# A change to a kernel

A Trainium2 kernel in raw Bass. Each change is traced through the code before it is run; then its result is given, and at the end why.

## The inputs

From the reference program:

~~~python
D_MODEL = 1024
BATCH = 1
SEQ = 256
DEPTH = 2
GROUP_WIDTH = D_MODEL // 2
D_MIX = 3 * GROUP_WIDTH
ATTN_HEADS = 4
ATTN_HEAD_DIM = GROUP_WIDTH // (2 * ATTN_HEADS)
Q_BLOCK = 128
SSD_HEAD_DIM = 64
SSD_HEADS = GROUP_WIDTH // SSD_HEAD_DIM
SSD_GROUPS = 2
SSD_STATE = 128
SSD_CONV = 4
SSD_CHUNK = 128
SSD_XBC = GROUP_WIDTH + 2 * SSD_GROUPS * SSD_STATE
SC_WIDTH = GROUP_WIDTH
SC_CONV = 3
D_FF = 2816
N_EXPERTS = 8
TOP_K = 2
D_FF_EXPERT = 3584
MOE_BLOCK = 256
EPS = 1e-6
QK_WIDTH = ATTN_HEADS * 2 * ATTN_HEAD_DIM
IN_WIDTHS = (QK_WIDTH, QK_WIDTH, ATTN_HEADS * 2 * ATTN_HEAD_DIM,
             GROUP_WIDTH, SSD_XBC, SSD_HEADS,
             SC_WIDTH, SC_WIDTH, SC_WIDTH)
IN_COLS = sum(IN_WIDTHS)
IN_SPLITS = tuple(int(v) for v in np.cumsum(IN_WIDTHS)[:-1])
kernel_name = 'hymba_style_diffattn_ssd_shortconv_moe'
~~~

The reference program's inputs, by name, type and shape:

~~~text
x: float32 [1, 256, 1024]
c: float32 [1, 1024]
w_mod: float32 [2, 1024, 6144]
b_mod: float32 [2, 6144]
norm_mix_pre: float32 [2, 1024]
norm_mix_post: float32 [2, 1024]
norm_ffn_pre: float32 [2, 1024]
norm_ffn_post: float32 [2, 1024]
w_in: float32 [2, 1024, 4616]
w_out: float32 [2, 1536, 1024]
lambda_qk: float32 [2, 4, 64]
attn_subln: float32 [2, 128]
ssd_conv_w: float32 [2, 4, 1024]
ssd_conv_b: float32 [2, 1024]
ssd_dt_bias: float32 [2, 8]
ssd_a_log: float32 [2, 8]
ssd_d: float32 [2, 8]
ssd_norm: float32 [2, 512]
sconv_w: float32 [2, 3, 512]
ffn_w1: float32 [1, 1024, 2816]
ffn_w3: float32 [1, 1024, 2816]
ffn_w2: float32 [1, 2816, 1024]
moe_router: float32 [1, 1024, 8]
moe_w1: float32 [1, 8, 1024, 3584]
moe_w3: float32 [1, 8, 1024, 3584]
moe_w2: float32 [1, 8, 3584, 1024]
~~~

## The kernel

This version passes the check below. Parts that the changes do not touch are left out, as marked.

~~~python
import math
from contextlib import ExitStack
import concourse.bass as bass
from concourse import mybir
ALU = mybir.AluOpType
ACT = mybir.ActivationFunctionType
AX = mybir.AxisListType
F32 = mybir.dt.float32
F32R = mybir.dt.float32r
I32 = mybir.dt.int32
U32 = mybir.dt.uint32
P = 128
EPS = 1e-6
NEG = -1e30
D = 1024
SEQ = 256
DEPTH = 2
GW = D // 2
HEADS = 4
HD = GW // (2 * HEADS)
SH, SP_, SG, SN = 8, 64, 2, 128
XBC = GW + 2 * SG * SN
SCONV, CCONV = 3, 4
FF = 2816
NE = 8
FE = 3584
KT = D // P
TT = SEQ // P
NM = 6 * KT
OFF = dict(q=0, k=GW, v=2 * GW, z=3 * GW, xbc=4 * GW, dt=4 * GW + XBC)
OFF["gb"] = OFF["dt"] + SH
OFF["gc"] = OFF["gb"] + GW
OFF["u"] = OFF["gc"] + GW
SLOT = 2048
RING = 6
STAGES = 2
JSTAGES = 3
FCH = 512
NCH = FE // FCH
JOB_SLOTS = NCH * 6
EXTRA = 3
NJOB = NE + EXTRA
NQ = FF // 256
NMOD = NM // 2
FIRST_MOD = 2 * KT // 2
OUTS = [("xbc", 0), ("xbc", 1), ("xbc", 2), ("xbc", 3), ("q", 0), ("q", 1), ("k", 0), ("k", 1),
        ("v", 0), ("v", 1), ("gc", 0), ("gc", 1), ("u", 0), ("u", 1), ("gb", 0), ("gb", 1),
        ("z", 0), ("z", 1)]
NOUT = len(OUTS)
TOKEN_MAJOR = ("v", "z")
WOUT_ORDER = [4, 5, 2, 3, 0, 1]
NU = HEADS * TT
AFTER_OUT = {
# ... lines 54 to 65 left out
def schedule():
    s = []
    staged = [DEPTH * (NOUT + len(WOUT_ORDER)) + 3 * NQ]
    def split(l=0):
        if staged[0]:
            staged[0] -= 1
            s.append(("split", l, 0))
    def mods(l, a, b):
        for i in range(a, b):
            s.append(("mod", l, i))
            s.append(("modcol", l, i))
    mods(0, 0, FIRST_MOD)
    s.append(("modfin", 0, 0))
    split()
    split()
    for l in range(DEPTH):
        s.append(("norm", l, 0))
        m = FIRST_MOD
        for i in range(NOUT):
            s.append(("out", l, i))
            split(l)
            if FIRST_MOD < m <= NMOD:
                s.append(("modcol", l, m - 1))
            if m < NMOD:
                s.append(("mod", l, m))
            m += 1
            s.extend((name, l, j) for name, j in AFTER_OUT.get(i, []))
        s.append(("modfin", l, 1))
        for n in range(len(WOUT_ORDER)):
            if n == 1:
                s.append(("pv", l, 7))
                s.append(("ssdT", l, 0))
            if n == 3:
                s.append(("attn", l, 0))
            if n == 4:
                s.append(("grow", l, 0))
            s.append(("wout", l, n))
            split(l)
        s.append(("post", l, 0))
        s.append(("norm", l, 1))
        s.append(("grow", l, 1))
        if l == 0:
            for q in range(NQ + 1):
                if q < NQ:
                    s.append(("up", l, q))
                    split(l)
                    s.append(("gate", l, q))
                    split(l)
                if q:
                    s.append(("down", l, q - 1))
                    split(l)
                if q and q <= FIRST_MOD:
                    mods(1, q - 1, q)
            s.append(("modfin", 1, 0))
            s.append(("post", l, 1))
    return s
RMS = ["pre_mix", "ssd", "attn", "post_mix", "pre_ffn", "post_ffn"]
RMS_OF = dict(pre_mix=D, ssd=GW // SG, attn=2 * HD, post_mix=D, pre_ffn=D, post_ffn=D)
def lam_init(layer):
    return 0.8 - 0.6 * math.exp(-0.3 * layer)
def build(nc, x, c, w_mod, b_mod, norm_mix_pre, norm_mix_post, norm_ffn_pre, norm_ffn_post,
          w_in, w_out, lambda_qk, attn_subln, ssd_conv_w, ssd_conv_b, ssd_dt_bias,
          ssd_a_log, ssd_d, ssd_norm, sconv_w, ffn_w1, ffn_w3, ffn_w2,
          moe_router, moe_w1, moe_w3, moe_w2, out):
    def k_rows(w, k0, nk, col, n):
        return w.rearrange("(t p) n -> p t n", p=P)[:, k0:k0 + nk, col:col + n]
    def out_slot(l, i):
        kind, half = OUTS[i]
        if kind in TOKEN_MAJOR:
            return k_rows(w_in[l], half * 4, 4, OFF[kind], 512)
        return k_rows(w_in[l], 0, KT, OFF[kind] + 256 * half, 256)
    SCHED = schedule()
    of_step = {"out": out_slot,
# ... lines 139 to 143 left out
    ND = len(staged_src)
# ... lines 145 to 153 left out
    NS = len(stream)
    stream_of = [n for n, (is_mod, _, _) in enumerate(stream) if not is_mod]
    stream_of_mod = [n for n, (is_mod, _, _) in enumerate(stream) if is_mod]
    assert n_st == ND and not any(m for m, _, _ in stream[-RING:])
    JOB = []
    for _ch in range(NCH + 1):
        if _ch < NCH:
            JOB += [("w1", _ch, 0), ("w1", _ch, 1), ("w3", _ch, 0), ("w3", _ch, 1)]
        if _ch:
            JOB += [("w2", _ch - 1, 0), ("w2", _ch - 1, 1)]
    assert len(JOB) == JOB_SLOTS and JOB_SLOTS % RING == 0 and JOB_SLOTS % JSTAGES == 0
    w1_v = moe_w1[0].rearrange("e (t p) n -> e p t n", p=P)
    w3_v = moe_w3[0].rearrange("e (t p) n -> e p t n", p=P)
    w2_v = moe_w2[0].rearrange("e (t p) n -> e p t n", p=P)
    def job_source(e, kind, ch, half):
        if kind == "w2":
            return w2_v[bass.ds(e, 1), :, ch * 4 + half * 2:ch * 4 + half * 2 + 2, :].rearrange("e p t n -> (e p) t n")
        v = w1_v if kind == "w1" else w3_v
        return v[bass.ds(e, 1), :, half * 4:half * 4 + 4, ch * FCH:(ch + 1) * FCH].rearrange("e p t n -> (e p) t n")
    with ExitStack() as ctx:
        def sb(name, shape, dt=F32, stack=ctx):
            return stack.enter_context(nc.sbuf_tensor(name, shape, dt))
        def sem(name):
            return ctx.enter_context(nc.semaphore(name))
        ring = sb("weight_ring", [P, RING, SLOT])
        st_hi = [sb(f"stage_hi{i}", [P, SLOT], F32R) for i in range(STAGES)]
        st_lo = [sb(f"stage_lo{i}", [P, SLOT], F32R) for i in range(STAGES)]
        x_tok = sb("x_tok", [P, TT, D])
        xn = sb("xn", [P, TT, D])
        h_hi = sb("h_hi", [P, KT, SEQ], F32R)
        h_lo = sb("h_lo", [P, KT, SEQ], F32R)
        qk = sb("qk", [P, KT, SEQ])
        praw = sb("praw", [P, 3, P])
        pcol = sb("pcol", [P, 3 * P])
        gate_row = sb("gate_row", [P, D])
        modc = sb("modc", [P, DEPTH, NM])
# ... lines 190 to 193 left out
        c_act = sb("c_act", [P, KT])
        ident = sb("ident", [P, P])
        ones = sb("ones", [P, P])
        upper = sb("upper", [P, P])
# ... lines 198 to 220 left out
        PADX = CCONV - 1
        PADU = SCONV - 1
# ... lines 223 to 251 left out
        mixer.close()
        dense = ExitStack()
        m = lambda name, shape, dt=F32: sb(name, shape, dt, dense)
        f_silu = m("f_silu", [P, 2, SEQ])
        f_act = m("f_act", [P, 2, SEQ])
        f_hi = m("f_hi", [P, 2, 2, SEQ], F32R)
        f_lo = m("f_lo", [P, 2, 2, SEQ], F32R)
        dense.close()
        m = sb
        jst_hi = st_hi + [m("stage_hi2", [P, SLOT], F32R)]
        jst_lo = st_lo + [m("stage_lo2", [P, SLOT], F32R)]
        y_moe = m("y_moe", [P, TT, D])
        xe_hi = m("xe_hi", [P, KT, P], F32R)
        xe_lo = m("xe_lo", [P, KT, P], F32R)
        m_silu = m("m_silu", [P, FCH])
        m_act = m("m_act", [P, 2, FCH])
        a_hi = m("a_hi", [P, 4, P], F32R)
        a_lo = m("a_lo", [P, 4, P], F32R)
        y_e = m("y_e", [P, D])
        sel = m("sel", [P, TT, P], F32R)
# ... lines 272 to 285 left out
        ps = ctx.enter_context(nc.psum_tensor("ps", [P, 8, 512], F32))
        def pair(b):
            return ps[:, b:b + 2, :].rearrange("p b n -> p (b n)")
        def mod_bank(l, i):
            return 3 if l and i < FIRST_MOD else 2
        SSDB = 3
        DTC, ACC, ALC, CBC = 0, 16, 32, 256
        UPB, GATEB, TPB, YB = 0, 1, 2, 4
        FREE = [3, 6, 7, 3]
        landed = [sem(f"weights_landed{i}") for i in range(RING)]
        hi_ready = sem("hi_ready")
        lo_ready = sem("lo_ready")
        st_used = sem("st_used")
        macc_ready = sem("macc_ready")
# ... lines 300 to 375 left out
        gat_done = sem("gat_done")
        xh_ready = sem("xh_ready")
        xl_ready = sem("xl_ready")
        sgt_done = sem("sgt_done")
        sgt_ready = sem("sgt_ready")
# ... lines 381 to 383 left out
        m_ac = sem("m_ac")
        m_tp = sem("m_tp")
# ... lines 386 to 389 left out
        sca_done = sem("sca_done")
# ... lines 391 to 393 left out
        def rq(l, name):
            return l * len(RMS) + RMS.index(name)
        def col(tile, row):
            return pcol[:, tile * P + row:tile * P + row + 1]
        def cols(tile, row, n):
            return pcol[:, tile * P + row:tile * P + row + n]
        ROW_BMOD = 8
        GAIN = {"pre_mix": 0, "post_mix": 16, "pre_ffn": 32, "post_ffn": 48}
        ROW_CW = 64
        ROW_CB, ROW_SW, ROW_SN, ROW_AS = 0, 16, 40, 48
        DT_BIAS, A_LOG, D_SKIP = range(3)
        NOUT_Z = OUTS.index(("z", 1)) + 1
        NOUT_V = OUTS.index(("v", 1)) + 1
        NOUT_GB = OUTS.index(("gb", 1)) + 1
        @block.sync
        def _(sp):
            sp.dma_start(x_tok[:], x.rearrange("b (t p) d -> p (b t) d", p=P)).then_inc(x_landed, 16)
            for n, (_, _, src) in enumerate(stream):
                if n >= RING:
                    was_mod, i, _ = stream[n - RING]
                    sp.wait_ge(macc_ready if was_mod else lo_ready, i + 1)
                sp.dma_start(ring[:, n % RING, :].rearrange("p (a b) -> p a b", a=src.shape[1]),
                             src).then_inc(landed[n % RING], 16)
            def load_expert(job, e):
                for i, (kind, ch, half) in enumerate(JOB):
                    s = (NS + i) % RING
                    sp.wait_ge(lo_ready, job * JOB_SLOTS + (ND + i - RING + 1))
                    src = job_source(e, kind, ch, half)
                    sp.dma_start(ring[:, s, :].rearrange("p (a b) -> p a b", a=src.shape[1]),
                                 src).then_inc(landed[s], 16)
            with sp.Fori(0, NE) as e:
                load_expert(e, e)
            sp.wait_ge(routed, 1)
            n_jobs = sp.value_load(njob[0:1, 0:1], min_val=NE, max_val=NJOB)
            with sp.If(n_jobs > NE):
                with sp.Fori(NE, n_jobs) as job:
                    e = sp.value_load(ejob[0:1, bass.ds(job, 1)], min_val=0, max_val=NE - 1)
                    load_expert(job, e)
            sp.wait_ge(x_ready, 2 * DEPTH)
            sp.dma_start(out.rearrange("b (t p) d -> p (b t) d", p=P), x_tok[:]).then_inc(stored, 16)
            sp.wait_ge(stored, 16)
        @block.gpsimd
        def _(pool):
# ... lines 437 to 455 left out
            def serve_rms(l, name, n):
                r = rq(l, name)
                pool.wait_ge(ss_ready, r + 1)
                nc.gpsimd.tensor_scalar(msq[:, r, 0:n], sumsq[:, r, 0:n], 1.0 / RMS_OF[name], EPS, ALU.mult, ALU.add)
                nc.gpsimd.drain()
                nc.gpsimd.tensor_tensor(rstd[:, r, 0:n], msq[:, r, 0:n], neghalf[:, 0:n],
                                        ALU.pow).then_inc(rstd_ready, 1)
# ... lines 463 to 490 left out
        def _(act):
# ... lines 492 to 517 left out
            def squares(l, name, parts, scratch):
                r = rq(l, name)
                for i, a in enumerate(parts):
                    if i and i % len(scratch) == 0:
                        nc.scalar.drain()
                    nc.scalar.activation(scratch[i % len(scratch)], a, ACT.Square, accum_out=sumsq[:, r, i:i + 1])
                nc.scalar.drain().then_inc(ss_ready, 1)
# ... lines 525 to 541 left out
            for name, l, i in SCHED:
                if name == "split":
                    n, k = stream_of[n_split], n_split
                    act.wait_ge(landed[n % RING], 16 * (n // RING + 1))
                    if k >= STAGES:
                        act.wait_ge(st_used, k - STAGES + 1)
                    nc.scalar.copy(st_hi[k % STAGES][:], ring[:, n % RING, :]).then_inc(hi_ready, 1)
                    n_split += 1
                elif name == "norm":
# ... lines 551 to 621 left out
                    act.wait_ge(grow_done, 2 * l + i + 1)
                    if i:
                        act.wait_ge(x_ready, 2 * l + 1)
                    elif l:
                        act.wait_ge(x_ready, 2 * l)
                    nc.scalar.copy(gate_row[:], pair(4 + 2 * i)).then_inc(grow_ready, 1)
                elif name == "post":
                    act.wait_ge(ysub_done, 2 * l + i + 1)
                    squares(l, ("post_mix", "post_ffn")[i], [pair(4 * i + 2 * t) for t in range(TT)], xn_scratch)
                elif name == "gate":
                    act.wait_ge(f_up, i + 1)
                    if i:
                        act.wait_ge(f_ac, i)
                    nc.scalar.activation(f_silu[:], ps[:, 0, :].rearrange("p (j n) -> p j n", j=2),
                                         ACT.Silu).then_inc(f_sl, 1)
                    act.wait_ge(f_ac, i + 1)
                    nc.scalar.copy(f_hi[:, i % 2], f_act[:]).then_inc(f_h, 1)
            for g in range(4):
                act.wait_ge(htok_done, g + 1)
                nc.scalar.copy(ht_hi[:, g // 2, (g % 2) * 512:(g % 2 + 1) * 512], ps[:, 4 + g % 2, :]).then_inc(htok_h, 1)
            act.wait_ge(r_del, 1)
            nc.scalar.activation(led[:], ldel[:], ACT.Exp).then_inc(r_exp, 1)
            nc.scalar.mul(selgT[:], maskq[:, 0:1, :].to_broadcast([P, TT, P]), 0.0).then_inc(sgt_ready, 1)
            def gathered_hi(job):
                for g in range(2):
                    act.wait_ge(gat_done, job * 4 + (g + 1))
                    nc.scalar.copy(xe_hi[:, 4 * g:4 * g + 4, :],
                                   ps[:, FREE[g], :].rearrange("p (k n) -> p k n", k=4)).then_inc(xh_ready, 1)
            act.wait_ge(routed, 1)
            act.wait_ge(st_used, ND)
            n_jobs = act.value_load(njob[0:1, 0:1], min_val=NE, max_val=NJOB)
            gathered_hi(0)
            with act.Fori(0, n_jobs) as job:
                def split(i):
                    n = NS + i
                    act.wait_ge(landed[n % RING], job * (16 * JOB_SLOTS // RING) + 16 * (n // RING + 1))
                    act.wait_ge(st_used, job * JOB_SLOTS + (ND + i - JSTAGES + 1))
                    nc.scalar.copy(jst_hi[i % JSTAGES][:], ring[:, n % RING, :]).then_inc(hi_ready, 1)
                def silu(ch):
                    act.wait_ge(m_up, job * NCH + (ch + 1))
                    if ch:
                        act.wait_ge(m_ac, job * NCH + ch)
                    nc.scalar.activation(m_silu[:], ps[:, UPB, :], ACT.Silu).then_inc(m_sl, 1)
                def transposed(ch):
                    act.wait_ge(m_tp, job * NCH + (ch + 1))
                    nc.scalar.copy(a_hi[:], ps[:, TPB, :].rearrange("p (k n) -> p k n", k=4)).then_inc(m_th, 1)
                for i in range(3):
                    split(i)
                act.wait_ge(m_dn, job + 1)
                nc.scalar.copy(y_e[:], pair(YB)).then_inc(ye_out, 1)
                split(3)
                silu(0)
                for ch in range(1, NCH + 1):
                    o = 4 if ch == 1 else 6 * ch - 2
                    split(o)
                    split(o + 1)
                    if ch < NCH:
                        split(o + 2)
                        split(o + 3)
                        silu(ch)
                        split(o + 4)
                        if ch == 1:
                            act.wait_ge(sgt_done, job + 1)
                            nc.scalar.copy(selgT[:], ps[:, 7, 0:TT * P].rearrange("p (t n) -> p t n", t=TT)).then_inc(sgt_ready, 1)
                        transposed(ch - 1)
                        split(o + 5)
                    else:
                        gathered_hi(job + 1)
                        transposed(ch - 1)
            act.wait_ge(m_dn, n_jobs + 1)
            nc.scalar.copy(y_e[:], pair(YB)).then_inc(ye_out, 1)
            act.wait_ge(ysub_done, 2 * DEPTH)
            squares(DEPTH - 1, "post_ffn", [y_moe[:, t, :] for t in range(TT)], xn_scratch)
        @block.vector
        def _(dve):
            nc.vector.memset(praw[:], 0.0).then_inc(zeroed, 1)
            dve.wait_ge(parT, 1)
            nc.vector.tensor_copy(pcol[:], ps[:, 7, 0:3 * P])
# ... lines 700 to 711 left out
            def per_head(a):
                return a.unsqueeze(2).to_broadcast([P, SH, SP_])
            def heads(a):
                return a.rearrange("p (h n) -> p h n", h=SH)
            def raw(a):
                return a.bitcast(F32)
            def norm(l, s):
# ... lines 719 to 724 left out
                for g in range(5):
# ... lines 726 to 733 left out
                    if g:
                        k = slice(2 * g - 2, 2 * g)
                        dve.wait_ge(hh_ready, 4 * n + g)
                        nc.vector.tensor_tensor(h_lo[:, k, :], hT[:, k, :], raw(h_hi[:, k, :]), ALU.subtract).then_inc(hl_ready, 1)
            def post_norm(l, s, name, parts):
                r = rq(l, name)
                dve.wait_ge(rstd_ready, r + 1)
                dve.wait_ge(grow_ready, 2 * l + s + 1)
                for t in range(TT):
                    nc.vector.scalar_tensor_tensor(out=xn[:, t, :], in0=parts[t], scalar=rstd[:, r, t:t + 1],
                                                   in1=gate_row[:], op0=ALU.mult, op1=ALU.mult)
                nc.vector.drain()
                nc.vector.tensor_tensor(x_tok[:], x_tok[:], xn[:], ALU.add)
                nc.vector.drain().then_inc(x_ready, 1)
            n_split = n_macc = 0
            for name, l, i in SCHED:
                if name == "split":
                    n, k = stream_of[n_split], n_split
                    dve.wait_ge(hi_ready, k + 1)
                    if k >= STAGES:
                        dve.wait_ge(st_used, k - STAGES + 1)
                    nc.vector.tensor_tensor(st_lo[k % STAGES][:], ring[:, n % RING, :], raw(st_hi[k % STAGES][:]),
                                            ALU.subtract).then_inc(lo_ready, 1)
                    n_split += 1
                elif name == "mod":
                    n = stream_of_mod[n_macc]
                    dve.wait_ge(landed[n % RING], 16 * (n // RING + 1))
                    if n_macc >= 2:
                        dve.wait_ge(mcol_done, n_macc - 1)
                    w = ring[:, n % RING, :].rearrange("p (k n) -> p k n", k=KT)
                    acc = macc[:, n_macc % 2, :]
                    for k in range(KT):
                        if k:
                            nc.vector.drain()
                            nc.vector.scalar_tensor_tensor(out=acc, in0=w[:, k, :], scalar=c_act[:, k:k + 1], in1=acc,
                                                           op0=ALU.mult, op1=ALU.add)
                        else:
                            nc.vector.tensor_scalar(acc, w[:, k, :], c_act[:, k:k + 1], None, ALU.mult)
                    nc.vector.drain().then_inc(macc_ready, 1)
                    n_macc += 1
                elif name == "modfin":
                    a, b = (0, 2 * KT) if i == 0 else (2 * KT, NM)
                    dve.wait_ge(mcol_done, NMOD * l + b // 2)
                    nc.vector.tensor_tensor(modc[:, l, a:b], ps[:, mod_bank(l, a // 2), a:b],
                                            cols(0, ROW_BMOD + NM * l + a, b - a), ALU.add)
# ... lines 779 to 889 left out
                elif name == "sconv":
                    dve.wait_ge(mixh_ready, 3 * l + 1)
                    nc.vector.tensor_tensor(sc_lo[:], gbT[:], raw(sc_hi[:]), ALU.subtract).then_inc(mixl_ready, 1)
                elif name == "ssdT":
                    dve.wait_ge(ssdT, l + 1)
# ... lines 895 to 898 left out
                    dve.wait_ge(mixh_ready, 3 * l + 2)
                    nc.vector.tensor_tensor(h_lo[:, 4:8, :], ssd_mixf, raw(h_hi[:, 4:8, :]), ALU.subtract).then_inc(mixl_ready, 1)
                elif name == "soft":
                    t = i % TT
# ... lines 903 to 929 left out
                elif name == "attn":
# ... lines 931 to 941 left out
                                                subc[:, l:l + 1], None, ALU.mult)
                    nc.vector.drain().then_inc(mixf_ready, 1)
                    dve.wait_ge(mixh_ready, 3 * l + 3)
                    nc.vector.tensor_tensor(h_lo[:, 0:4, :], att_mixf, raw(h_hi[:, 0:4, :]), ALU.subtract).then_inc(mixl_ready, 1)
                elif name == "gate":
                    dve.wait_ge(f_sl, i + 1)
                    dve.wait_ge(f_gt, i + 1)
                    if i:
                        dve.wait_ge(f_h, i)
                    nc.vector.tensor_tensor(f_act[:], f_silu[:], ps[:, 1, :].rearrange("p (j n) -> p j n", j=2),
                                            ALU.mult).then_inc(f_ac, 1)
                    dve.wait_ge(f_h, i + 1)
                    nc.vector.tensor_tensor(f_lo[:, i % 2], f_act[:], raw(f_hi[:, i % 2]), ALU.subtract).then_inc(f_l, 1)
                elif name == "post":
                    post_norm(l, i, ("post_mix", "post_ffn")[i], [pair(4 * i + 2 * t) for t in range(TT)])
            nc.vector.memset(y_moe[:], 0.0)
            dve.wait_ge(lg_done, 1)
            nc.vector.tensor_copy(lg[:], ps[:, 6, 0:TT * NE].rearrange("p (t e) -> p t e", t=TT))
            nc.vector.drain()
# ... lines 961 to 1029 left out
            def select(job, table_job):
                for t in range(TT):
                    one = lambda a: a[:, t, bass.ds(table_job, 1)]
                    nc.vector.tensor_scalar(sel[:, t, :], iota[:], one(posj), one(mskj), ALU.is_equal, ALU.mult)
                    nc.vector.tensor_scalar(selg[:, t, :], iota[:], one(posj), one(gtsj), ALU.is_equal, ALU.mult)
                nc.vector.drain().then_inc(sel_ready, 1)
            def gathered_lo(job):
                for g in range(2):
                    dve.wait_ge(gat_done, job * 4 + (g + 3))
                    nc.vector.tensor_copy(xe_lo[:, 4 * g:4 * g + 4, :],
                                          ps[:, FREE[2 + g], :].rearrange("p (k n) -> p k n", k=4)).then_inc(xl_ready, 1)
            def scattered(job):
                for g in range(4):
                    t, half = g // 2, g % 2
                    dve.wait_ge(sca_done, job * 4 + (g + 1))
                    y = y_moe[:, t, half * 512:(half + 1) * 512]
                    nc.vector.tensor_tensor(y, y, ps[:, FREE[g], :], ALU.add).then_inc(sca_out, 1)
            select(0, 0)
            gathered_lo(0)
            with dve.Fori(0, n_jobs) as job:
                def split(i):
                    n = NS + i
                    dve.wait_ge(hi_ready, job * JOB_SLOTS + (ND + i + 1))
                    nc.vector.tensor_tensor(jst_lo[i % JSTAGES][:], ring[:, n % RING, :], raw(jst_hi[i % JSTAGES][:]),
                                            ALU.subtract).then_inc(lo_ready, 1)
                def product(ch):
                    dve.wait_ge(m_sl, job * NCH + (ch + 1))
                    dve.wait_ge(m_gt, job * NCH + (ch + 1))
                    nc.vector.tensor_tensor(m_act[:, ch % 2, :], m_silu[:], ps[:, GATEB, :], ALU.mult).then_inc(m_ac, 1)
                def transposed(ch):
                    dve.wait_ge(m_th, job * NCH + (ch + 1))
                    nc.vector.tensor_tensor(a_lo[:], ps[:, TPB, :].rearrange("p (k n) -> p k n", k=4), raw(a_hi[:]),
                                            ALU.subtract).then_inc(m_tl, 1)
                for i in range(4):
                    split(i)
                for ch in range(1, NCH + 1):
                    o = 4 if ch == 1 else 6 * ch - 2
                    split(o)
                    product(ch - 1)
                    split(o + 1)
                    if ch == 1:
                        scattered(job)
                    if ch < NCH:
                        split(o + 2)
                        split(o + 3)
                        if ch == 4:
                            dve.wait_ge(sgt_done, job + 1)
                            select(job + 1, job + 1)
                        split(o + 4)
                        transposed(ch - 1)
                        split(o + 5)
                    else:
                        gathered_lo(job + 1)
                        transposed(ch - 1)
            scattered(n_jobs)
            nc.vector.drain().then_inc(ysub_done, 1)
            post_norm(DEPTH - 1, 1, "post_ffn", [y_moe[:, t, :] for t in range(TT)])
        @block.tensor
        def _(pe):
            used = [0]
            def weights(l, name, i):
                k = used[0]
                used[0] += 1
                pe.wait_ge(lo_ready, k + 1)
                a = staged_src[k].shape[1]
                return [s[k % STAGES][:].rearrange("p (a b) -> p a b", a=a) for s in (st_hi, st_lo)]
            mm = nc.tensor.matmul
            def product(dst, left, right, start, stop):
                (lh, ll), (rh, rl) = left, right
                mm(dst, lh, rh, start=start, stop=False)
                mm(dst, lh, rl, start=False, stop=False)
                return mm(dst, ll, rh, start=False, stop=stop)
            pe.wait_ge(par_landed, 18 * 16)
            pe.wait_ge(consts, 1)
            pe.wait_ge(zeroed, 1)
            for i in range(3):
                last = nc.tensor.transpose(ps[:, 7, i * P:(i + 1) * P], praw[:, i, :], ident[:])
            last.then_inc(parT, 1)
            def mix_parts(tile, t):
                s = slice(t * P, (t + 1) * P)
                if tile >= 8:
                    return sc_hi[:, tile - 8, s], sc_lo[:, tile - 8, s]
                return h_hi[:, tile, s], h_lo[:, tile, s]
            n_mcol = 0
            for name, l, i in SCHED:
                if name == "modcol":
# ... lines 1116 to 1118 left out
                    if i == FIRST_MOD:
                        pe.wait_ge(mod_ready, 2 * l + 1)
                    pe.wait_ge(macc_ready, n_mcol + 1)
                    for j in range(2):
                        last = mm(ps[:, b, 2 * i + j:2 * i + j + 1], macc[:, n_mcol % 2, j * P:(j + 1) * P], ones[:, 0:1],
# ... lines 1124 to 1139 left out
                elif name == "out":
                    kind, half = OUTS[i]
                    n = NOUT * l + i
                    if kind in TOKEN_MAJOR:
# ... lines 1144 to 1146 left out
                        for t in range(TT):
                            for k in range(4):
                                kt = 4 * half + k
                                s = slice(t * P, (t + 1) * P)
                                last = product(ps[:, t, :], (h_hi[:, kt, s], h_lo[:, kt, s]), (wh[:, k, :], wl[:, k, :]),
                                               kt == 0, kt == KT - 1)
                        last.then_inc(st_used, 1)
                        if half:
                            nc.tensor.drain().then_inc(proj_done, 2)
                    else:
                        if n >= 2:
                            pe.wait_ge(proj_out, n - 1)
                        wh, wl = weights(l, name, i)
                        for j in range(2):
                            s = slice(j * P, (j + 1) * P)
                            for k in range(KT):
                                last = product(ps[:, i % 2, j * SEQ:(j + 1) * SEQ], (wh[:, k, s], wl[:, k, s]),
                                               (h_hi[:, k, :], h_lo[:, k, :]), k == 0, k == KT - 1)
                        last.then_inc(st_used, 1)
                        nc.tensor.drain().then_inc(proj_done, 1)
                elif name == "dt":
                    for t in range(TT):
# ... lines 1169 to 1262 left out
                elif name == "wout":
# ... lines 1264 to 1271 left out
                    for k in range(2):
                        for t in range(TT):
                            for half in range(2):
                                s = slice(half * 512, (half + 1) * 512)
                                last = product(ps[:, 2 * t + half, :], mix_parts(2 * r + k, t), (wh[:, k, s], wl[:, k, s]),
                                               i == 0 and k == 0, i == 5 and k == 1)
                    last.then_inc(st_used, 1)
                    if i == 5:
                        nc.tensor.drain().then_inc(ysub_done, 1)
                elif name in ("up", "gate"):
                    b = 0 if name == "up" else 1
                    if i == 0 and b == 0:
                        pe.wait_ge(grow_ready, 2 * l + 2)
                    if i:
                        pe.wait_ge(f_ac if b else f_sl, i)
                    wh, wl = weights(l, name, i)
                    for j in range(2):
                        s = slice(j * P, (j + 1) * P)
                        for k in range(KT):
                            last = product(ps[:, b, j * SEQ:(j + 1) * SEQ], (wh[:, k, s], wl[:, k, s]),
                                           (h_hi[:, k, :], h_lo[:, k, :]), k == 0, k == KT - 1)
                    last.then_inc(st_used, 1)
                    nc.tensor.drain().then_inc(f_gt if b else f_up, 1)
                elif name == "down":
                    wh, wl = weights(l, name, i)
                    pe.wait_ge(f_l, i + 1)
                    for k in range(2):
                        for t in range(TT):
                            for half in range(2):
                                s, ts = slice(half * 512, (half + 1) * 512), slice(t * P, (t + 1) * P)
                                last = product(ps[:, 4 + 2 * t + half, :], (f_hi[:, i % 2, k, ts], f_lo[:, i % 2, k, ts]),
                                               (wh[:, k, s], wl[:, k, s]), i == 0 and k == 0, i == NQ - 1 and k == 1)
                    last.then_inc(st_used, 1)
                    if i == NQ - 1:
                        nc.tensor.drain().then_inc(ysub_done, 1)
            pe.wait_ge(grow_ready, 2 * DEPTH)
            for t in range(TT):
# ... lines 1309 to 1330 left out
            def gather(job):
                pe.wait_ge(sel_ready, job + 1)
                for g in range(4):
                    if g == 3:
                        pe.wait_ge(xh_ready, job * 2 + 1)
                    src = (ht_hi, ht_lo)[g // 2]
                    for k in range(4):
                        kt = 4 * (g % 2) + k
                        for t in range(TT):
                            last = mm(ps[:, FREE[g], k * P:(k + 1) * P], src[:, t, kt * P:(kt + 1) * P], sel[:, t, :],
                                      start=(t == 0), stop=(t == TT - 1))
                    last.then_inc(gat_done, 1)
            def scatter(job):
                pe.wait_ge(ye_out, job + 1)
                pe.wait_ge(sgt_ready, job + 1)
                for g in range(4):
                    t, half = g // 2, g % 2
                    if g == 3:
                        pe.wait_ge(sca_out, job * 4 + 1)
                    mm(ps[:, FREE[g], :], selgT[:, t, :], y_e[:, half * 512:(half + 1) * 512],
                       start=True, stop=True).then_inc(sca_done, 1)
            pe.wait_ge(routed, 1)
            n_jobs = pe.value_load(njob[0:1, 0:1], min_val=NE, max_val=NJOB)
            gather(0)
            with pe.Fori(0, n_jobs) as job:
                slot = [0]
                def job_weights(kind):
                    i = slot[0]
                    assert JOB[i][0] == kind
                    pe.wait_ge(lo_ready, job * JOB_SLOTS + (ND + i + 1))
                    slot[0] += 1
                    a = 2 if kind == "w2" else 4
                    return [s[i % JSTAGES][:].rearrange("p (a b) -> p a b", a=a) for s in (jst_hi, jst_lo)]
                pe.wait_ge(xh_ready, job * 2 + 2)
                pe.wait_ge(xl_ready, job * 2 + 2)
                for ch in range(NCH + 1):
                    if ch < NCH:
                        for b, kind in ((UPB, "w1"), (GATEB, "w3")):
                            if ch:
                                pe.wait_ge(m_sl if b == UPB else m_ac, job * NCH + ch)
                            for kh in range(2):
                                wh, wl = job_weights(kind)
                                for k in range(4):
                                    kt = 4 * kh + k
                                    last = product(ps[:, b, :], (xe_hi[:, kt, :], xe_lo[:, kt, :]),
                                                   (wh[:, k, :], wl[:, k, :]), kt == 0, kt == KT - 1)
                                last.then_inc(st_used, 1)
                            nc.tensor.drain().then_inc(m_up if b == UPB else m_gt, 1)
                    if ch == 0:
                        scatter(job)
                    if ch == 1:
                        pe.wait_ge(sca_out, job * 4 + 3)
                        for t in range(TT):
                            last = nc.tensor.transpose(ps[:, 7, t * P:(t + 1) * P], selg[:, t, :], ident[:])
                        last.then_inc(sgt_done, 1)
                    if ch == NCH:
                        pe.wait_ge(sca_out, job * 4 + 4)
                        pe.wait_ge(sgt_ready, job + 2)
                        gather(job + 1)
                    if ch:
                        pe.wait_ge(m_ac, job * NCH + ch)
                        for k in range(4):
                            last = nc.tensor.transpose(ps[:, TPB, k * P:(k + 1) * P], m_act[:, (ch - 1) % 2, k * P:(k + 1) * P], ident[:])
                        last.then_inc(m_tp, 1)
                        pe.wait_ge(m_tl, job * NCH + ch)
                        for kh in range(2):
                            wh, wl = job_weights("w2")
                            for k in range(2):
                                for half in range(2):
                                    s = slice(half * 512, (half + 1) * 512)
                                    kk = 2 * kh + k
                                    last = product(ps[:, YB + half, :], (a_hi[:, kk, :], a_lo[:, kk, :]),
                                                   (wh[:, k, s], wl[:, k, s]), ch == 1 and kk == 0, ch == NCH and kk == 3)
                            last.then_inc(st_used, 1)
                nc.tensor.drain().then_inc(m_dn, 1)
            scatter(n_jobs)
_INS = ["x", "c", "w_mod", "b_mod", "norm_mix_pre", "norm_mix_post", "norm_ffn_pre", "norm_ffn_post",
        "w_in", "w_out", "lambda_qk", "attn_subln", "ssd_conv_w", "ssd_conv_b", "ssd_dt_bias",
        "ssd_a_log", "ssd_d", "ssd_norm", "sconv_w", "ffn_w1", "ffn_w3", "ffn_w2",
        "moe_router", "moe_w1", "moe_w3", "moe_w2"]
_OUTS = [((1, SEQ, D), "float32")]
def kernel(**inputs):
    import numpy as _np
    import concourse.bacc as _bacc
    from concourse import mybir as _mybir
    from concourse.bass_utils import run_bass_kernel_spmd as _run
    nc = _bacc.Bacc("TRN2", target_bir_lowering=False, num_devices=1)
    arrays, args = {}, []
    for name in _INS:
        a = _np.ascontiguousarray(inputs[name])
        arrays[f"in_{name}_dram"] = a
        args.append(nc.dram_tensor(f"in_{name}_dram", a.shape, _mybir.dt.from_np(a.dtype), kind="ExternalInput").ap())
    for i, (shape, dtype) in enumerate(_OUTS):
        dt = _mybir.dt.from_np(_np.dtype(dtype))
        args.append(nc.dram_tensor(f"out_{i}_dram", shape, dt, kind="ExternalOutput").ap())
# ... lines 1426 to 1429 left out
~~~

## The check

Each version is built for the chip and then run in the instruction-level simulator with its race detector on. The run must end, and the outputs must be finite and agree with the reference within bounds. A version can fail by a data race, a semaphore race, a deadlock, NaN or inf, wrong values, a read of memory that it has not written, or a refusal by the build. The simulator fills memory that was never written with NaN and refuses most reads of bytes that still belong to an earlier tile.

## Change 1, to the kernel above

~~~diff
--- before.py
+++ after.py
@@ -32,9 +32,10 @@
 OFF["gc"] = OFF["gb"] + GW
 OFF["u"] = OFF["gc"] + GW
 SLOT = 2048
-RING = 6
-STAGES = 2
-JSTAGES = 3
+RING = 7
+STAGES = 3
+JSTAGES = 6
+LEAD = 3
 FCH = 512
 NCH = FE // FCH
 JOB_SLOTS = NCH * 6
@@ -76,15 +77,17 @@
             s.append(("modcol", l, i))
     mods(0, 0, FIRST_MOD)
     s.append(("modfin", 0, 0))
-    split()
-    split()
+    for _ in range(LEAD):
+        split()
+    next_mod = 0
     for l in range(DEPTH):
         s.append(("norm", l, 0))
-        m = FIRST_MOD
+        m = FIRST_MOD if l == 0 else next_mod
+        first = m
         for i in range(NOUT):
             s.append(("out", l, i))
             split(l)
-            if FIRST_MOD < m <= NMOD:
+            if first < m <= NMOD:
                 s.append(("modcol", l, m - 1))
             if m < NMOD:
                 s.append(("mod", l, m))
@@ -114,9 +117,11 @@
                 if q:
                     s.append(("down", l, q - 1))
                     split(l)
-                if q and q <= FIRST_MOD:
-                    mods(1, q - 1, q)
-            s.append(("modfin", 1, 0))
+                if q:
+                    mods(1, next_mod, next_mod + 2)
+                    next_mod += 2
+                    if next_mod == FIRST_MOD:
+                        s.append(("modfin", 1, 0))
             s.append(("post", l, 1))
     return s
 RMS = ["pre_mix", "ssd", "attn", "post_mix", "pre_ffn", "post_ffn"]
@@ -175,9 +180,10 @@
             return stack.enter_context(nc.sbuf_tensor(name, shape, dt))
         def sem(name):
             return ctx.enter_context(nc.semaphore(name))
-        ring = sb("weight_ring", [P, RING, SLOT])
+        with ExitStack() as loading:
+            ring = sb("weight_ring", [P, RING, SLOT], F32, loading)
+        ring_lo = sb("lo_ring", [P, RING, SLOT], F32R)
         st_hi = [sb(f"stage_hi{i}", [P, SLOT], F32R) for i in range(STAGES)]
-        st_lo = [sb(f"stage_lo{i}", [P, SLOT], F32R) for i in range(STAGES)]
         x_tok = sb("x_tok", [P, TT, D])
         xn = sb("xn", [P, TT, D])
         h_hi = sb("h_hi", [P, KT, SEQ], F32R)
@@ -258,8 +264,7 @@
         f_lo = m("f_lo", [P, 2, 2, SEQ], F32R)
         dense.close()
         m = sb
-        jst_hi = st_hi + [m("stage_hi2", [P, SLOT], F32R)]
-        jst_lo = st_lo + [m("stage_lo2", [P, SLOT], F32R)]
+        jst_hi = st_hi + [m(f"stage_hi{i}", [P, SLOT], F32R) for i in range(STAGES, JSTAGES)]
         y_moe = m("y_moe", [P, TT, D])
         xe_hi = m("xe_hi", [P, KT, P], F32R)
         xe_lo = m("xe_lo", [P, KT, P], F32R)
@@ -411,13 +416,13 @@
             for n, (_, _, src) in enumerate(stream):
                 if n >= RING:
                     was_mod, i, _ = stream[n - RING]
-                    sp.wait_ge(macc_ready if was_mod else lo_ready, i + 1)
+                    sp.wait_ge(macc_ready if was_mod else st_used, i + 1)
                 sp.dma_start(ring[:, n % RING, :].rearrange("p (a b) -> p a b", a=src.shape[1]),
                              src).then_inc(landed[n % RING], 16)
             def load_expert(job, e):
                 for i, (kind, ch, half) in enumerate(JOB):
                     s = (NS + i) % RING
-                    sp.wait_ge(lo_ready, job * JOB_SLOTS + (ND + i - RING + 1))
+                    sp.wait_ge(st_used, job * JOB_SLOTS + (ND + i - RING + 1))
                     src = job_source(e, kind, ch, half)
                     sp.dma_start(ring[:, s, :].rearrange("p (a b) -> p a b", a=src.shape[1]),
                                  src).then_inc(landed[s], 16)
@@ -628,12 +633,13 @@
                 elif name == "post":
                     act.wait_ge(ysub_done, 2 * l + i + 1)
                     squares(l, ("post_mix", "post_ffn")[i], [pair(4 * i + 2 * t) for t in range(TT)], xn_scratch)
-                elif name == "gate":
+                elif name == "up":
                     act.wait_ge(f_up, i + 1)
                     if i:
                         act.wait_ge(f_ac, i)
                     nc.scalar.activation(f_silu[:], ps[:, 0, :].rearrange("p (j n) -> p j n", j=2),
                                          ACT.Silu).then_inc(f_sl, 1)
+                elif name == "gate":
                     act.wait_ge(f_ac, i + 1)
                     nc.scalar.copy(f_hi[:, i % 2], f_act[:]).then_inc(f_h, 1)
             for g in range(4):
@@ -679,15 +685,15 @@
                         split(o + 2)
                         split(o + 3)
                         silu(ch)
+                        transposed(ch - 1)
                         split(o + 4)
                         if ch == 1:
                             act.wait_ge(sgt_done, job + 1)
                             nc.scalar.copy(selgT[:], ps[:, 7, 0:TT * P].rearrange("p (t n) -> p t n", t=TT)).then_inc(sgt_ready, 1)
-                        transposed(ch - 1)
                         split(o + 5)
                     else:
+                        transposed(ch - 1)
                         gathered_hi(job + 1)
-                        transposed(ch - 1)
             act.wait_ge(m_dn, n_jobs + 1)
             nc.scalar.copy(y_e[:], pair(YB)).then_inc(ye_out, 1)
             act.wait_ge(ysub_done, 2 * DEPTH)
@@ -752,7 +758,7 @@
                     dve.wait_ge(hi_ready, k + 1)
                     if k >= STAGES:
                         dve.wait_ge(st_used, k - STAGES + 1)
-                    nc.vector.tensor_tensor(st_lo[k % STAGES][:], ring[:, n % RING, :], raw(st_hi[k % STAGES][:]),
+                    nc.vector.tensor_tensor(ring_lo[:, n % RING, :], ring[:, n % RING, :], raw(st_hi[k % STAGES][:]),
                                             ALU.subtract).then_inc(lo_ready, 1)
                     n_split += 1
                 elif name == "mod":
@@ -948,6 +954,7 @@
                     dve.wait_ge(f_gt, i + 1)
                     if i:
                         dve.wait_ge(f_h, i)
+                        nc.vector.drain()
                     nc.vector.tensor_tensor(f_act[:], f_silu[:], ps[:, 1, :].rearrange("p (j n) -> p j n", j=2),
                                             ALU.mult).then_inc(f_ac, 1)
                     dve.wait_ge(f_h, i + 1)
@@ -1050,7 +1057,7 @@
                 def split(i):
                     n = NS + i
                     dve.wait_ge(hi_ready, job * JOB_SLOTS + (ND + i + 1))
-                    nc.vector.tensor_tensor(jst_lo[i % JSTAGES][:], ring[:, n % RING, :], raw(jst_hi[i % JSTAGES][:]),
+                    nc.vector.tensor_tensor(ring_lo[:, n % RING, :], ring[:, n % RING, :], raw(jst_hi[i % JSTAGES][:]),
                                             ALU.subtract).then_inc(lo_ready, 1)
                 def product(ch):
                     dve.wait_ge(m_sl, job * NCH + (ch + 1))
@@ -1075,12 +1082,12 @@
                         if ch == 4:
                             dve.wait_ge(sgt_done, job + 1)
                             select(job + 1, job + 1)
+                        transposed(ch - 1)
                         split(o + 4)
-                        transposed(ch - 1)
                         split(o + 5)
                     else:
+                        transposed(ch - 1)
                         gathered_lo(job + 1)
-                        transposed(ch - 1)
             scattered(n_jobs)
             nc.vector.drain().then_inc(ysub_done, 1)
             post_norm(DEPTH - 1, 1, "post_ffn", [y_moe[:, t, :] for t in range(TT)])
@@ -1092,7 +1099,8 @@
                 used[0] += 1
                 pe.wait_ge(lo_ready, k + 1)
                 a = staged_src[k].shape[1]
-                return [s[k % STAGES][:].rearrange("p (a b) -> p a b", a=a) for s in (st_hi, st_lo)]
+                return [s.rearrange("p (a b) -> p a b", a=a)
+                        for s in (st_hi[k % STAGES][:], ring_lo[:, stream_of[k] % RING, :])]
             mm = nc.tensor.matmul
             def product(dst, left, right, start, stop):
                 (lh, ll), (rh, rl) = left, right
@@ -1360,7 +1368,13 @@
                     pe.wait_ge(lo_ready, job * JOB_SLOTS + (ND + i + 1))
                     slot[0] += 1
                     a = 2 if kind == "w2" else 4
-                    return [s[i % JSTAGES][:].rearrange("p (a b) -> p a b", a=a) for s in (jst_hi, jst_lo)]
+                    return [s.rearrange("p (a b) -> p a b", a=a)
+                            for s in (jst_hi[i % JSTAGES][:], ring_lo[:, (NS + i) % RING, :])]
+                def transpose(ch):
+                    pe.wait_ge(m_ac, job * NCH + (ch + 1))
+                    for k in range(4):
+                        last = nc.tensor.transpose(ps[:, TPB, k * P:(k + 1) * P], m_act[:, ch % 2, k * P:(k + 1) * P], ident[:])
+                    last.then_inc(m_tp, 1)
                 pe.wait_ge(xh_ready, job * 2 + 2)
                 pe.wait_ge(xl_ready, job * 2 + 2)
                 for ch in range(NCH + 1):
@@ -1376,6 +1390,8 @@
                                                    (wh[:, k, :], wl[:, k, :]), kt == 0, kt == KT - 1)
                                 last.then_inc(st_used, 1)
                             nc.tensor.drain().then_inc(m_up if b == UPB else m_gt, 1)
+                            if ch and b == UPB:
+                                transpose(ch - 1)
                     if ch == 0:
                         scatter(job)
                     if ch == 1:
@@ -1384,14 +1400,11 @@
                             last = nc.tensor.transpose(ps[:, 7, t * P:(t + 1) * P], selg[:, t, :], ident[:])
                         last.then_inc(sgt_done, 1)
                     if ch == NCH:
+                        transpose(ch - 1)
                         pe.wait_ge(sca_out, job * 4 + 4)
                         pe.wait_ge(sgt_ready, job + 2)
                         gather(job + 1)
                     if ch:
-                        pe.wait_ge(m_ac, job * NCH + ch)
-                        for k in range(4):
-                            last = nc.tensor.transpose(ps[:, TPB, k * P:(k + 1) * P], m_act[:, (ch - 1) % 2, k * P:(k + 1) * P], ident[:])
-                        last.then_inc(m_tp, 1)
                         pe.wait_ge(m_tl, job * NCH + ch)
                         for kh in range(2):
                             wh, wl = job_weights("w2")
@@ -1403,6 +1416,8 @@
                                                    (wh[:, k, s], wl[:, k, s]), ch == 1 and kk == 0, ch == NCH and kk == 3)
                             last.then_inc(st_used, 1)
                 nc.tensor.drain().then_inc(m_dn, 1)
+            pe.wait_ge(xh_ready, n_jobs * 2 + 2)
+            pe.wait_ge(xl_ready, n_jobs * 2 + 2)
             scatter(n_jobs)
 _INS = ["x", "c", "w_mod", "b_mod", "norm_mix_pre", "norm_mix_post", "norm_ffn_pre", "norm_ffn_post",
         "w_in", "w_out", "lambda_qk", "attn_subln", "ssd_conv_w", "ssd_conv_b", "ssd_dt_bias",
~~~

### Trace

1. Hunks in order.
- `RING` 7, `STAGES` 3, `JSTAGES` 6, `LEAD` 3.
- `schedule`: three leading splits; layer 1 gets two mods per FFN trip; `modfin(1,0)` moves to `next_mod == 8`.
- `ring` is allocated in a scope that closes at once; `ring_lo` (F32R, same shape) follows; `st_lo` and `jst_lo` go; three more `stage_hi`.
- SP refills wait on `st_used` instead of `lo_ready`.
- ACT: dense silu moves to "up"; job `transposed` moves earlier.
- DVE: splits write `ring_lo`; a drain in "gate"; `transposed` moves earlier.
- PE: lo parts come from `ring_lo`; `transpose(ch-1)` into bank 2 follows w1; two waits before the last `scatter`.

2. Left out: the construction of `stream`, part of "modcol", the PSUM banks of `norm`, several allocations.

3. Asserts. `JOB_SLOTS` = 42, 42 % 7 = 0, 42 % 6 = 0, and `16 * JOB_SLOTS // RING` = 96 is six landings a slot a job. Staged total 2·24 + 33 = 81. Layer 0 issues 3 + 18 + 6 + 33 = 60 splits and layer 1 the last 21. Layer 1's last mod comes at out 1, so the final seven stream entries are splits.

4. Mod counts. q = 1..11 gives `next_mod` = 22, and `NMOD` = 24. Layer 1's loop: i=0 mod 22; i=1 modcol 22, mod 23; i=2 modcol 23. Each of the 24 appears once. `modfin(1,0)` at q=4 waits `mcol_done` ≥ 32, met by modcol 7. Modcol 8 at q=5 waits `mod_ready` ≥ 3, which that modfin precedes. No cycle.

5. Does a shared ring slot get read under the wrong name? One slot's life, taking `ring_lo` on the freed bytes of `ring`: DMA writes `ring`; ACT reads it after `landed`; DVE waits `hi_ready ≥ k+1`, reads `ring` and writes `ring_lo` at identical offsets; PE waits `lo_ready ≥ k+1` and reads `ring_lo[:, stream_of[k] % RING]`; SP waits `st_used ≥ i+1` and rewrites `ring`. Every read follows a write under its own name. The overlap is exact, not partial, and `tensor_tensor` has no two-port mode according to the Trainium skill, "VectorE: DVE Perf Modes". `st_used` rides on the last matmul, and the Trainium skill, "PSUM — Partial Sum Buffer", states that matmuls start and complete in program order, so the earlier reads are finished as well. Mod slots are read as `ring` after their DMA and released by `macc_ready`.

6. Can the later release stall the stream? Let j be the item PE consumed just before in the schedule; the split that follows is j+3 and waits `st_used ≥ j+1`, met by item j. FFN pattern S S S M M, looking seven entries back:
- first and second S: a mod of an earlier trip, already done;
- third S (j+3): staged j−2;
- first M: staged j−1; second M: staged j, which is down q−1, scheduled before it.
Layer 0's out-loop pattern S M, in steady state: a mod looks back to staged j, a split to an older mod. Each wait of these patterns points backward in the schedule.

7. Job ring. Load i of job 0 reuses the slot of stream entry NS+i−7, staged index ND+i−7, so the count ND+i−6 is right. ACT's `split(i)` waits `st_used ≥ job·42+ND+i−5`. For job 1, i=0, that is 37 past ND, so slot 36, the last user of `jst_hi[0]`, is consumed. For i=41 it needs slot 35 (w1 of ch 6), which PE finishes without further help from ACT. Stages 3 to 5 overlay mixer bytes, and `act.wait_ge(st_used, ND)` precedes their first write.

8. Dense FFN. Silu q waits `f_up ≥ q+1` and `f_ac ≥ q`, so `f_silu` is free. PE's up q waits `f_sl ≥ q`. DVE's write of `f_act` in trip q follows ACT's read through `f_h ≥ q` and its own `f_lo` read through the new drain. `f_hi[:, q % 2]` was read by down q−2, which precedes the drain behind `f_gt` q+1, and that leads to `f_ac ≥ q+1`. Closed.

9. Bank 2 in the job loop. `transpose(ch-1)` waits `m_ac ≥ ch`. The previous readers are covered by `pe.wait_ge(m_tl, ...)` of the previous trip, and for ch=1 by the previous job's last such wait. ACT reads after `m_tp`, DVE after `m_th`, so the two never share the bank. `a_hi` is rewritten after `m_tp`, which follows w2(ch−2) in matmul order, including ch=7 where no drain lies between.

10. Job-loop cycle check at ch=2 (o=10). ACT's splits 10 to 13 need at most slot 7 consumed and slot 6 released for the load. DVE runs split 10, product(1), splits 11 to 13, then waits `m_th`. PE runs w1, transpose(1), w3, then waits `m_tl`. From PE, ACT's silu(2) and transposed(1) need only w1 and the transpose; silu(2) also waits for `m_ac` from product(1). At PE's ch=0, `scatter`'s wait on `sca_out` needs DVE's splits 4 and 5, which ACT issues right after silu(0). At ch=7 PE transposes before `gather`; ACT does transposed(6) and then `gathered_hi`, which supplies `xh_ready` for g=3. All chains resolve.

11. Tail. `m_tl` no longer implies that `gathered_lo` has finished, so the last `scatter` could have overwritten banks 3 and 7 early. The new waits for `n_jobs·2+2` close this, and gathers 0..n_jobs give exactly 2(n_jobs+1) increments on each semaphore.

12. Bank 2 across layers. `mod_bank(1, 8..21)` is 2, so columns 16 to 43 are now written during layer 0's FFN and read only at `modfin(1,1)`. The printed users in between are up (0), gate (1), down and post (4 to 7), and out (0, 1). Post-mix's read of bank 2 ends before up 0. A new neighbour whose banks are not printed is `norm(1,0)`; no printed line overwrites the columns.

13. Space, in 8 KiB slots per partition. Shared part: 6+2+2 = 10 before, 7+3 = 10 now with the overlay. The MoE part grows from two slots to three, 8 KiB more. Printed names come to about 129 KiB shared and 55 KiB MoE, 184 KiB against about 208 usable in the Trainium skill, "SBUF — State Buffer". `ht_hi`, `ht_lo`, `macc` and others are unprinted, so the total cannot be formed.

14. Weighing. No printed line yields a race, a cycle or a wrong count. The riskiest new access is the DMA refill over bytes that PE reads as `ring_lo`, closed by `sp.wait_ge(... st_used, i + 1)` and its job form. What stays open rests on unprinted lines: first the SBUF total at build, then whether `norm` touches bank 2 (wrong values), then hidden PE steps that now learn one split less about DVE's progress from `lo_ready`. The forecast is a pass, with moderate confidence.

Verdict before the run: it passes the check (chance of passing: 57 in 100).

### Result

The version passed the check.

## Why change 1 passed

A near version failed with a data race:

~~~text
PsumBankConflict: PSUM bank conflict (core 0): PE WRITE(ps) and the earlier DVE READ(ps) both use PSUM bank 3, partitions 0-31, and nothing orders them: the earlier instruction is DVE instruction #1522 and engine PE is only synchronized with DVE instructions through #1520.
Prior Instruction I-4409 : DVE TensorCopy wait:S[gat_done]>=R[DVE_tmp_4406] out=[dt.float32r@xe_lo_set+512:[[1024, 128], [1, 512]]] in=[dt.float32@ps_set+1536:[[4096, 128], [1, 512]]]  update:S[xl_ready]++1
[cut]
~~~

From that version to this one:

~~~diff
--- before.py
+++ after.py
@@ -1417,4 +1417,6 @@
                             last.then_inc(st_used, 1)
                 nc.tensor.drain().then_inc(m_dn, 1)
+            pe.wait_ge(xh_ready, n_jobs * 2 + 2)
+            pe.wait_ge(xl_ready, n_jobs * 2 + 2)
             scatter(n_jobs)
 _INS = ["x", "c", "w_mod", "b_mod", "norm_mix_pre", "norm_mix_post", "norm_ffn_pre", "norm_ffn_post",
~~~

The weakest place is bank 3 after the job loop. The change puts DVE's `transposed(ch - 1)` before `gathered_lo(job + 1)`. Before, `pe.wait_ge(m_tl, ...)` at `ch == NCH` came from an instruction behind both gathered copies, and that protected the final `scatter(n_jobs)`; now `m_tl` fires ahead of them. Inside the loop, `pe.wait_ge(xl_ready, job * 2 + 2)` covers `scatter(job)`; the last scatter has no loop head.

The near version shows this. I-4409 reads `ps_set+1536` (3·512, bank 3, `FREE[3]`) into `xe_lo_set+512`: the g=1 copy of `gathered_lo`. The PE write is not named; it is likely g=0 of `scatter(n_jobs)`, into `FREE[0]` = 3, and #1520 is likely the `a_lo` subtract behind `m_tl`.

The deciding rule is in the message and in the Trainium skill, "PSUM — Partial Sum Buffer", which agree: two engines on one bank × quadrant need a semaphore between them. `pe.wait_ge(xl_ready, n_jobs * 2 + 2)` supplies it: gathers 0 to `n_jobs` give two increments each, so the count includes that copy. The `xh_ready` wait covers ACT's reads of banks 3 and 6, but by the printed code these were already ordered: `scatter(n_jobs)` waits for `ye_out` at `n_jobs + 1`, which ACT's last `y_e` copy gives after `gathered_hi(n_jobs)`. A version with only one of the two waits was not run. The chip was not run.

The trace in hindsight. Step 11 decided it: it saw that `m_tl` stopped covering `gathered_lo`, named banks 3 and 7, and counted 2(n_jobs+1). Step 14 ranked the ring refill riskiest, while the observed failure lay in the tail.

Steps 3 and 6 rested on the unprinted `stream`, step 7 on the mixer overlay, steps 12 and 13 on unprinted banks and tensors. Step 5 assumed that `ring_lo` takes the bytes of `ring`; otherwise printed names alone would need 184 + 56 = 240 KiB, so the build supports it. The pass settles space at the build, and bank 2 across `norm` and the hidden PE steps for the simulator only.

To carry over. When two instructions on one engine swap order, list every wait on the semaphore of the one that moved earlier and check which PSUM reads it no longer covers. Check the call after the loop separately, since waits at the loop head do not reach it.
